# A change to a kernel

A Trainium2 kernel in raw Bass. Each change is traced through the code before it is run; then its result is given, and at the end why.

## The inputs

From the reference program:

~~~python
D_MODEL = 1024
BATCH = 1
SEQ = 256
DEPTH = 2
HEAD_DIM = 64
N_MIXERS = 4
N_HEADS = D_MODEL // (N_MIXERS * HEAD_DIM)
W_A = N_HEADS * HEAD_DIM
W_B = N_HEADS * HEAD_DIM
W_C = N_HEADS * HEAD_DIM
W_D = N_HEADS * HEAD_DIM
D_MIX = W_A + W_B + W_C + W_D
IN_COLS = 3 * W_A + 2 * W_B + 3 * W_C + 3 * W_D
MOBA_BLOCK = 256
MOBA_TOPK = 3
MOBA_Q_CHUNK = 32
SGU_CHUNK = 128
CONV_WIDTH = 3
DILATED_PATTERNS = ((128, 1), (512, 4), (2048, 16))
D_FF = 2816
N_EXPERTS = 8
TOP_K = 2
MOE_BLOCK = 256
N_DENSE = (DEPTH + 1) // 2
N_MOE = DEPTH // 2
RMS_EPS = 1e-6
LN_EPS = 1e-5
ATTN_SCALE = HEAD_DIM ** -0.5
kernel_name = 'hybrid_moba_sgu_conv_dilated_moe_block'
_drawn_inputs = setup_inputs
def setup_inputs(seed: int = 0) -> dict:
    key = jax.random.key(seed)
    ks = jax.random.split(key, 18)
    def nrm(k, shape, scale):
        return jax.random.normal(k, shape, jnp.float32) * scale
    return {
        'x': nrm(ks[0], (BATCH, SEQ, D_MODEL), 1.0),
        'g_mix': 1.0 + nrm(ks[1], (DEPTH, D_MODEL), 0.02),
        'w_in': nrm(ks[2], (DEPTH, D_MODEL, IN_COLS), D_MODEL ** -0.5),
        'sgu_ln_g': 1.0 + nrm(ks[3], (DEPTH, W_B), 0.02),
        'sgu_w': nrm(ks[4], (DEPTH, N_HEADS, SGU_CHUNK, SGU_CHUNK), SGU_CHUNK ** -0.5),
        'sgu_b': nrm(ks[5], (DEPTH, N_HEADS, SGU_CHUNK), 0.02),
        'conv_w': nrm(ks[6], (DEPTH, CONV_WIDTH, W_C), CONV_WIDTH ** -0.5),
        'w_out': nrm(ks[7], (DEPTH, D_MIX, D_MODEL), D_MIX ** -0.5),
        'g_ffn': 1.0 + nrm(ks[8], (DEPTH, D_MODEL), 0.02),
        'dense_w_gate': nrm(ks[9], (N_DENSE, D_MODEL, D_FF), D_MODEL ** -0.5),
        'dense_w_up': nrm(ks[10], (N_DENSE, D_MODEL, D_FF), D_MODEL ** -0.5),
        'dense_w_down': nrm(ks[11], (N_DENSE, D_FF, D_MODEL), D_FF ** -0.5),
        'router_w': nrm(ks[12], (N_MOE, D_MODEL, N_EXPERTS), D_MODEL ** -0.5),
        'moe_w_gate': nrm(ks[13], (N_MOE, N_EXPERTS, D_MODEL, D_FF), D_MODEL ** -0.5),
        'moe_w_up': nrm(ks[14], (N_MOE, N_EXPERTS, D_MODEL, D_FF), D_MODEL ** -0.5),
        'moe_w_down': nrm(ks[15], (N_MOE, N_EXPERTS, D_FF, D_MODEL), D_FF ** -0.5),
        'g_final': 1.0 + nrm(ks[16], (D_MODEL,), 0.02),
    }
def setup_inputs(seed=0):
    import zlib
    import numpy as np
    out = dict(_drawn_inputs(seed))
    spreads = {}
    factors = {'sgu_ln_g': 3.694, 'sgu_b': 3.52, 'g_final': 2.862}
    for name, (base, spread) in spreads.items():
        noise = np.random.default_rng([zlib.crc32(name.encode()), seed]).standard_normal(out[name].shape)
        drawn = base * np.exp(spread * noise) if base else spread * noise
        out[name] = __import__('jax').numpy.asarray(drawn.astype(out[name].dtype))
    for name, factor in factors.items():
        out[name] = (out[name] * factor).astype(out[name].dtype)
    return out
~~~

## The kernel

This version passes the check below. Parts that the changes do not touch are left out, as marked.

~~~python
from contextlib import ExitStack
import concourse.bass as bass
from concourse import mybir
P = 128
TOK = 256
T = TOK // P
D = 1024
KD = D // P
F = 2816
GC = F // 4
HC = GC // 2
UE = 4 * GC
NE = 8
H, DH = 4, 64
W = H * DH
RING = 3
FH = F // 2 // P
C_E, C_IOTA, C_MA, C_MD, C_U, C_ONE, C_CAUS, C_TIE = 0, 258, 386, 642, 898, 1026, 1154, 1282
C_ALL = C_TIE + 64
U_IN, U_OUT, U_DENSE, U_MOE = (0, 39), (11, 50), 15, 54
ORDER = (0, 1, 8, 9, 4, 3, 6, 7, 2, 10, 5)
DENSE = ([(w, 0, i) for i in range(4) for w in "gu"] + [("g", 1, 0), ("u", 1, 0), ("g", 1, 1), ("u", 1, 1),
# ... lines 23 to 25 left out
FAR = 1000.0
# ... lines 27 to 37 left out
def build(nc, x, g_mix, w_in, sgu_ln_g, sgu_w, sgu_b, conv_w, w_out, g_ffn, dense_w_gate, dense_w_up, dense_w_down,
          router_w, moe_w_gate, moe_w_up, moe_w_down, g_final, consts, out):
    f32, f32r, i32 = mybir.dt.float32, mybir.dt.float32r, mybir.dt.int32
    ALU, ACT, AX = mybir.AluOpType, mybir.ActivationFunctionType, mybir.AxisListType
    ctx = ExitStack()
    with ctx:
        def sb(name, shape, dt=f32, stack=ctx):
            return stack.enter_context(nc.sbuf_tensor(name, shape, dt))
        def sem(name):
            return ctx.enter_context(nc.semaphore(name))
        raw = sb("raw", [P, RING, UE])
        whi = sb("whi", [P, RING, UE], f32r)
        wlo = sb("wlo", [P, RING, UE], f32r)
        xs = sb("xs", [P, T, D])
        hThi = sb("hThi", [P, KD, TOK], f32r)
        hTlo = sb("hTlo", [P, KD, TOK], f32r)
        gain = sb("gain", [P, D])
        cst = sb("cst", [P, C_ALL])
        sgb = sb("sgb", [P, H])
        small = sb("small", [P, 64])
        rowsum = sb("rowsum", [P, 2, T, H])
        rinv = sb("rinv", [P, 2, T, H])
        negmax = sb("negmax", [P, 2, T, H])
        stats = sb("stats", [P, T, 8])
# ... lines 62 to 67 stand in the diff
        qkT = sb("qkT", [P, 2, 4, TOK], stack=mixer_stack)
        sc0 = sb("sc0", [P, 2, H, P], stack=mixer_stack)
        sc1 = sb("sc1", [P, 2, H, TOK], stack=mixer_stack)
        pT = sb("pT", [P, 3, H, P], stack=mixer_stack)
        zw1 = sb("zw1", [P, T, W], stack=mixer_stack)
        convb = sb("convb", [P, 3, W], stack=mixer_stack)
        lngb = sb("lngb", [P, W], stack=mixer_stack)
        sgw = sb("sgw", [P, H, P], stack=mixer_stack)
        sgm = sb("sgm", [P, H, P], stack=mixer_stack)
        mixer_stack.close()
        aThi = sb("aThi", [P, F], f32r)
        aTlo = sb("aTlo", [P, F], f32r)
        act_b = sb("act_b", [P, F])
        dense_stack = ExitStack()
        act2 = sb("act2", [P, F], stack=dense_stack)
        dense_stack.close()
        hhi = sb("hhi", [P, T, D], f32r)
        hlo = sb("hlo", [P, T, D], f32r)
        yb = sb("yb", [P, D])
        sel = sb("sel", [P, T, P], f32r)
        selT = sb("selT", [P, T, P], f32r)
        raw3 = sb("raw3", [P, UE])
        xg_ffn = act_b[:, 0:T * D].rearrange("p (t d) -> p t d", t=T)
        acts = [a[:].rearrange("p (t n) -> p t n", t=T) for a in (act_b, act2)]
        y_hi, y_lo = hThi[:, :, P:TOK], hTlo[:, :, P:TOK]
        aTf = z[:, 0, 0:KD * TOK].rearrange("p (k n) -> p k n", k=KD)
# ... lines 94 to 106 stand in the diff
        tp_filled, tp_hi, tp_lo = sem("tp_filled"), sem("tp_hi"), sem("tp_lo")
        act_step = sem("act_step")
        dve_step = sem("dve_step")
        z_ready, sgw_masked, gelu_done, conv_in = sem("z_ready"), sem("sgw_masked"), sem("gelu_done"), sem("conv_in")
        qk_filled, qk_ready = sem("qk_filled"), sem("qk_ready")
        sc_filled, sc_read, nm_ready, p_ready = sem("sc_filled"), sem("sc_read"), sem("nm_ready"), sem("p_ready")
        ln_var, ln_sd, vn_ready = sem("ln_var"), sem("ln_sd"), sem("vn_ready")
        sgT_filled, sgT_ready, sv_filled, cv_filled = sem("sgT_filled"), sem("sgT_ready"), sem("sv_filled"), sem("cv_filled")
        pT_filled, pT_ready, o_filled, y_ready = sem("pT_filled"), sem("pT_ready"), sem("o_filled"), sem("y_ready")
        x_ready = sem("x_ready")
        d_silu, d_mul, d_tf, d_thi, d_tlo, d_added = (sem("d_silu"), sem("d_mul"), sem("d_tf"), sem("d_thi"),
                                                      sem("d_tlo"), sem("d_added"))
        h_split, hTf_ready, lg_filled, lg_ready = sem("h_split"), sem("hTf_ready"), sem("lg_filled"), sem("lg_ready")
        ex_in, ex_ready, msk_ready, rk_filled, cnt_ready = (sem("ex_in"), sem("ex_ready"), sem("msk_ready"),
                                                            sem("rk_filled"), sem("cnt_ready"))
        sel0_ready = sem("sel0_ready")
        sel_ready = sem("sel_ready")
        t_filled = [sem("t_filled0"), sem("t_filled1")]
        t_freed = [sem("t_freed0"), sem("t_freed1")]
        a_hi = sem("a_hi")
        a_filled, a_freed = sem("a_filled"), sem("a_freed")
        g_filled, g_freed = sem("g_filled"), sem("g_freed")
        m_silu, m_mul, m_yhi, m_y = sem("m_silu"), sem("m_mul"), sem("m_yhi"), sem("m_y")
        c_filled, c_read = sem("c_filled"), sem("c_read")
        f_x, f_ss, f_v, f_sd, f_r, out_done, gainf_in = (sem("f_x"), sem("f_ss"), sem("f_v"), sem("f_sd"), sem("f_r"),
                                                         sem("out_done"), sem("gainf_in"))
        f_out = [sem("f_out0"), sem("f_out1")]
        f_step = sem("f_step")
        slot_moved = sem("slot_moved")
        def raw_slot(n):
            m = n - U_MOE
            s = m % (RING + 1) if m >= 0 else n % RING
            count = n // RING + 1 if m < 0 else m // (RING + 1) + 1 + (U_MOE // RING if s < RING else 0)
# ... lines 140 to 142 left out
        def tp_bank(q, b):
            return (2 if q == 3 else 4) + tp_group(q, b)
        gather_bank = (2, 3, 0, 1)
        block = ctx.enter_context(nc.Block())
        x_t = x[0].rearrange("(t p) d -> p t d", p=P)
# ... lines 148 to 153 left out
        def _(sp):
            def load(n, src, off, block_unit=False):
                s, slot, _ = raw_slot(n)
                if n - U_MOE == RING:
                    sp.wait_ge(y_ready, 14)
                else:
                    sp.wait_ge(lo_ready, off + (n - (RING if n - U_MOE < RING else RING + 1) + 1))
                sp.dma_start(blk(slot) if block_unit else slot, src).then_inc(raw_in[s], 16)
            def gain_load(src, q):
                if q:
                    sp.wait_ge(xg_ready, 4 * q)
                sp.dma_start(gain[:], src.partition_broadcast(P)).then_inc(gain_in, 16)
            def column_load(n, w, rows, c0, width):
                v = w.rearrange("(k p) n -> p k n" if rows == KD else "(p k) n -> p k n", p=P)[:, :, c0:c0 + width]
                s = n % RING
                if n >= RING:
                    sp.wait_ge(lo_ready, n - RING + 1)
                dst = raw[:, s, 0:rows * width].rearrange("p (k n) -> p k n", k=rows)
                sp.dma_start(dst, v).then_inc(raw_in[s], 16)
            def mixer_constants(l):
                if l:
                    sp.wait_ge(y_ready, l * 7)
                sp.dma_start(convb[:], conv_w[l].partition_broadcast(P)).then_inc(mixc_in, 16)
                sp.dma_start(lngb[:], sgu_ln_g[l].partition_broadcast(P)).then_inc(mixc_in, 16)
                sp.dma_start(sgb[:], sgu_b[l].rearrange("g t -> t g"), allow_slow_non_contiguous=True).then_inc(mixc_in, 16)
            def mixer_sgu(l):
                sp.dma_start(sgw[:], sgu_w[l].rearrange("g t s -> t g s")).then_inc(sgw_in, 16)
            def w_in_loads(l, a, b):
                for i in range(a, b):
                    column_load(U_IN[l] + i, w_in[l], KD, ORDER[i] * W, W)
# ... lines 184 to 194 stand in the diff
            gain_load(g_ffn[0], 1)
            w_out_loads(0)
            for i, (kind, half, g) in enumerate(DENSE):
                if kind == "d":
                    rows = slice(half * FH * P, (half + 1) * FH * P)
                    column_load(U_DENSE + i, dense_w_down[0][rows], FH, g * 256, 256)
                else:
                    w = {"g": dense_w_gate, "u": dense_w_up}[kind][0]
                    column_load(U_DENSE + i, w, KD, half * 2 * GC + g * HC, HC)
# ... lines 204 to 211 left out
            sp.dma_start(wr[:], router_w[0].rearrange("(k p) e -> p k e", p=P)).then_inc(wr_in, 16)
# ... lines 213 to 227 left out
            sp.wait_ge(xg_ready, 16)
            sp.dma_start(gain[:], g_final.partition_broadcast(P)).then_inc(gainf_in, 16)
            sp.wait_ge(cnt_ready, 1)
# ... lines 231 to 234 left out
            for t in range(T):
                sp.wait_ge(f_out[t], 1)
                sp.dma_start(out_t[:, t, :], xg_ffn[:, t, :]).then_inc(out_done, 16)
            sp.wait_ge(out_done, 16 * T)
        @block.scalar
        def _(act):
            def split(n, off=0, rounds=0):
                s, (rs, slot, count) = n % RING, raw_slot(n)
                act.wait_ge(raw_in[rs], 16 * count + rounds * 16)
                if n >= RING:
                    act.wait_ge(unit_used, off + (n - RING + 1))
                nc.scalar.activation(whi[:, s, :], slot, ACT.Copy).then_inc(hi_ready, 1)
            def split_w(n, width):
                s = n % RING
                act.wait_ge(raw_in[s], 16 * (n // RING + 1))
                if n >= RING:
                    act.wait_ge(unit_used, n - RING + 1)
                nc.scalar.activation(whi[:, s, 0:width], raw[:, s, 0:width], ACT.Copy).then_inc(hi_ready, 1)
            def hi_part(q, b):
                act.wait_ge(tp_filled, 4 * q + b + 1)
# ... lines 255 to 276 stand in the diff
                        split_w(U_IN[l] + i, KD * 256)
                    m = i - 3
                    act.wait_ge(unit_used, U_IN[l] + m + 1)
                    if m == 0:
                        act.wait_ge(rs_ready, 2 * l + 1)
                    for t in range(T):
                        nc.scalar.activation(z[:, t, ORDER[m] * W:(ORDER[m] + 1) * W], ps[:, m % 2, t * W:(t + 1) * W],
                                             ACT.Copy, scale=small[:, 6 + t:7 + t]).then_inc(z_ready, 1)
                    if i in (5, 7):
                        a = (i - 5) // 2
                        act.wait_ge(qk_filled, 2 * l + a + 1)
                        nc.scalar.activation(qkT[:, a, :, :].rearrange("p b n -> p (b n)"),
                                             ps[:, 2:4, :].rearrange("p b n -> p (b n)"),
                                             ACT.Copy).then_inc(qk_ready, 1)
# ... lines 291 to 294 left out
                    if i == 9:
                        act.wait_ge(ln_var, l + 1)
                        nc.scalar.activation(small[:, 10:12], small[:, 8:10], ACT.Sqrt).then_inc(ln_sd, 1)
                    if i in (9, 10):
                        a = i - 9
                        for t, sc in ((0, sc0), (1, sc1)):
                            act.wait_ge(nm_ready, 4 * l + 2 * a + t + 1)
                            for h in range(H):
                                nc.scalar.activation(sc[:, a, h, :], sc[:, a, h, :], ACT.Exp,
                                                     bias=negmax[:, a, t, h:h + 1],
                                                     accum_out=rowsum[:, a, t, h:h + 1]).then_inc(p_ready, 1)
                    if i == 10:
                        act.wait_ge(sgT_filled, l + 1)
                        nc.scalar.activation(sgw[:].rearrange("p g t -> p (g t)"), ps[:, 2, :], ACT.Copy).then_inc(sgT_ready, 1)
                    if i in (11, 12):
                        for j in range(3):
                            act.wait_ge(pT_filled, 6 * l + 3 * (i - 11) + j + 1)
                            nc.scalar.activation(pT[:, j, :, :].rearrange("p h n -> p (h n)"), ps[:, 3 + j, :],
                                                 ACT.Copy).then_inc(pT_ready, 1)
                hi_part(3 * l + 1, 0)
                split_w(U_OUT[l] + 2, KD * 256)
                for b in range(1, 4):
# ... lines 317 to 322 stand in the diff
                    n = U_DENSE + i
                    split_w(n, KD * 256 if i >= 24 else UE)
                    kind, half, g = DENSE[i - 3]
                    if kind == "g":
                        act.wait_ge(unit_used, n - 2)
                        if i == 3:
                            act.wait_ge(rs_ready, 2)
                        for t in range(T):
                            nc.scalar.activation(acts[half][:, t, g * HC:(g + 1) * HC], ps[:, t, 0:HC], ACT.Silu,
                                                 scale=small[:, 6 + t:7 + t]).then_inc(d_silu, 1)
                    uses = {12: (0, 1), 13: (2, 3), 14: (4, 5), 22: range(6, 12)}.get(i, ())
                    for u in uses:
                        t, j = divmod(u % 6, 3)
                        m = min(4, FH - 4 * j)
                        act.wait_ge(d_tf, u + 1)
# ... lines 338 to 346 stand in the diff
            dense()
# ... lines 348 to 364 stand in the diff
                nc.scalar.activation(dst, ps[:, gather_bank[part], :].rearrange("p (k n) -> p k n", k=4),
                                     ACT.Copy).then_inc(g_freed, 1)
            def expert(base, off, rounds, uses, use_off, k, k0, last):
                use = uses
                for i in range(5, 29):
                    if not (last and i >= U_EXPERT):
                        split(base + i, off, rounds)
# ... lines 372 to 377 left out
                    if i == 7:
                        for t in range(T):
                            b = use % 2
                            act.wait_ge(t_filled[b], use_off + (use // 2 + 1))
                            nc.scalar.activation(selT[:, t, :], ps[:, 6 + b, 0:P], ACT.Copy).then_inc(t_freed[b], 1)
                            use += 1
                    for j in {12: (0,), 13: (1,), 14: (2,), 20: (3, 4), 21: (5,)}.get(i, ()):
                        half, jj = divmod(j, 3)
# ... lines 386 to 394 left out
                        nc.scalar.activation(aThi[:, c0:c0 + m * P], ps[:, bank, 0:m * P], ACT.Copy).then_inc(a_hi, 1)
                    if not last and 22 <= i < 26:
                        gather_copy(k * 4 + (4 * k0 + i - 17), i - 22)
                    if i == 26:
                        act.wait_ge(unit_used, off + (base + U_EXPERT))
                        nc.scalar.activation(y_hi, ps[:, 4:6, :].rearrange("p b (k n) -> p (b k) n", n=P), ACT.Copy).then_inc(m_yhi, 1)
            def experts(p):
                base, uses = U_MOE + p * NE * U_EXPERT, p * PASS_USES
                if p:
                    for i in range(3):
                        split(base + i)
                for k in range(4):
                    gather_copy(4 * NE * p + k + 1, k)
                for i in range(3, 5):
                    split(base + i)
                with act.Fori(0, NE - 1) as e:
                    nc.scalar.activation(small[:, 31:32], small[:, 30:31], ACT.Silu).then_inc(act_step, 1)
                    expert(base, e * U_EXPERT, e * (U_EXPERT // (RING + 1)), uses, e * (T_USES // 2), e, NE * p, False)
                e = NE - 1
                expert(base + e * U_EXPERT, 0, 0, uses + e * T_USES, 0, e, NE * p, True)
            experts(0)
            act.wait_ge(cnt_ready, 1)
# ... lines 417 to 419 left out
            nc.scalar.activation(small[:, 31:32], small[:, 30:31], ACT.Sqrt).then_inc(act_step, 1)
            for t in range(T):
# ... lines 422 to 424 left out
                nc.scalar.activation(yb[:], xs[:, t, :], ACT.Square, accum_out=small[:, 16 + t:17 + t]).then_inc(f_ss, 1)
            act.wait_ge(f_v, 1)
            nc.scalar.activation(small[:, 20:22], small[:, 18:20], ACT.Sqrt).then_inc(f_sd, 1)
            act.wait_ge(f_r, 1)
            act.wait_ge(xg_ready, 4 * 4 + 2)
            nc.scalar.activation(xg_ffn[:, 1, :], xg_ffn[:, 1, :], ACT.Copy, scale=small[:, 25:26]).then_inc(f_out[1], 1)
        @block.vector
        def _(dve):
            steps = [0]
            def link(ins):
                steps[0] += 1
                ins.then_inc(dve_step, 1)
                dve.wait_ge(dve_step, steps[0])
            def split(n, off=0, width=UE):
                s, (_, slot, _) = n % RING, raw_slot(n)
                dve.wait_ge(hi_ready, off + (n + 1))
                nc.vector.tensor_tensor(wlo[:, s, 0:width], slot[:, 0:width], whi[:, s, 0:width].bitcast(f32),
                                        ALU.subtract).then_inc(lo_ready, 1)
            def inverse_root(v, sd, r, t1, step, done=None):
                step(nc.vector.reciprocal(r, sd))
                step(nc.vector.tensor_tensor(t1, r, r, ALU.mult))
                step(nc.vector.scalar_tensor_tensor(t1, t1, -0.5, v, ALU.mult, ALU.mult))
                last = nc.vector.scalar_tensor_tensor(r, t1, 1.5, r, ALU.add, ALU.mult)
                if done is None:
                    step(last)
                else:
                    last.then_inc(done, 1)
# ... lines 452 to 457 stand in the diff
            def norm(q, tq):
# ... lines 459 to 466 stand in the diff
                dve.wait_ge(tp_hi, 4 * q + b + 1)
                g = tp_group(q, b)
                nc.vector.tensor_tensor(hTlo[:, 2 * g:2 * g + 2, :],
                                        ps[:, tp_bank(q, b), :].rearrange("p (k n) -> p k n", k=2),
                                        hThi[:, 2 * g:2 * g + 2, :].bitcast(f32),
                                        ALU.subtract).then_inc(tp_lo, 1)
# ... lines 473 to 476 left out
            def mixer(l, xg):
# ... lines 478 to 481 left out
                def scores(a):
                    for t, sc in ((0, sc0), (1, sc1)):
                        wd = P * (t + 1)
                        mask = masks[a][:, TOK - wd:TOK].unsqueeze(1).to_broadcast([P, 2, wd])
                        for par in range(2):
                            dve.wait_ge(sc_filled, 8 * l + 4 * a + 2 * t + par + 1)
                            nc.vector.scalar_tensor_tensor(
                                sc[:, a, par::2, :], ps[:, 4 + 2 * t + par, 0:2 * wd].rearrange("p (h n) -> p h n", h=2),
                                float(DH) ** -0.5, mask, ALU.mult, ALU.add).then_inc(sc_read, 1)
                        dve.wait_ge(sc_read, 8 * l + 4 * a + 2 * t + 2)
                        link(nc.vector.tensor_reduce(negmax[:, a, t, :], sc[:, a, :, :], op=ALU.max, axis=AX.X))
                        nc.vector.tensor_scalar(negmax[:, a, t, :], negmax[:, a, t, :], -1.0, None,
                                                ALU.mult).then_inc(nm_ready, 1)
                def attention_out(a):
# ... lines 496 to 498 left out
                    for t in range(T):
                        c0 = 3 * a * W
                        nc.vector.tensor_tensor(per_head(ymix[:, t, c0:c0 + W]), per_head(ps[:, (6, 1)[a], t * W:(t + 1) * W]),
                                                heads(rinv[:, a, t, :]), ALU.mult).then_inc(y_ready, 1)
# ... lines 503 to 547 left out
                for j in range(4):
# ... lines 549 to 552 left out
                    nc.vector.tensor_tensor(xs[:, :, sl], ps[:, j, :].rearrange("p (t n) -> p t n", t=T), xs[:, :, sl],
                                            ALU.add).then_inc(x_ready, 1)
                    dve.wait_ge(x_ready, 4 * l + j + 1)
                    gained(2 * l + 1, xg, j)
            def dense():
                for i in range(3, 27):
# ... lines 559 to 561 left out
                    kind, half, g = DENSE[i - 3]
                    if kind == "u":
                        dve.wait_ge(d_silu, 8 * half + 2 * g + 2)
                        dve.wait_ge(unit_used, n - 2)
                        for t in range(T):
                            a = acts[half][:, t, g * HC:(g + 1) * HC]
                            nc.vector.scalar_tensor_tensor(a, ps[:, 2 + t, 0:HC], small[:, 6 + t:7 + t], a,
                                                           ALU.mult, ALU.mult).then_inc(d_mul, 1)
                    uses = {12: (0, 1), 13: (2, 3), 14: (4, 5), 22: range(6, 12)}.get(i, ())
                    for u in uses:
# ... lines 572 to 576 left out
                        nc.vector.tensor_tensor(lo, ps[:, T_BANK[u], 0:m * P].rearrange("p (c n) -> p c n", c=m),
                                                hi.bitcast(f32), ALU.subtract).then_inc(d_tlo, 1)
                    if kind == "d":
                        dve.wait_ge(unit_used, n - 2)
                        sl = slice(g * 256, (g + 1) * 256)
                        if half:
                            dve.wait_ge(d_added, 4 * half)
                        nc.vector.tensor_tensor(xs[:, :, sl], ps[:, 6 + g % 2, :].rearrange("p (t n) -> p t n", t=T),
                                                xs[:, :, sl], ALU.add).then_inc(d_added, 1)
                        if half:
# ... lines 587 to 599 stand in the diff
            dense()
            norm(2, 3)
# ... lines 602 to 613 stand in the diff
                                             ALU.mult))
            above = yb[:, 0:T * NE * NE].rearrange("p (t e f) -> p t e f", t=T, e=NE)
            tied = yb[:, T * NE * NE:2 * T * NE * NE].rearrange("p (t e f) -> p t e f", t=T, e=NE)
            other = logit.unsqueeze(2).to_broadcast([P, T, NE, NE])
            own = logit.unsqueeze(3).to_broadcast([P, T, NE, NE])
            lower = cst[:, C_TIE:C_TIE + NE * NE].rearrange("p (e f) -> p e f", e=NE)
            link(nc.vector.tensor_tensor(above, other, own, ALU.is_gt))
            link(nc.vector.tensor_tensor(tied, other, own, ALU.is_equal))
# ... lines 622 to 645 stand in the diff
                bank, done = (j - 3, a_freed) if j in (3, 4) else (6 + use % 2, t_freed[use % 2])
                dve.wait_ge(a_hi, seen)
                c0 = (half * FH + 4 * jj) * P
                nc.vector.tensor_tensor(aTlo[:, c0:c0 + m * P], ps[:, bank, 0:m * P],
                                        aThi[:, c0:c0 + m * P].bitcast(f32), ALU.subtract).then_inc(done, 1)
            def combine_add(bank, part, e, done):
                t, half = divmod(part, 2)
                xpart = xs[:, t, half * 512:(half + 1) * 512]
                nc.vector.scalar_tensor_tensor(xpart, ps[:, bank, :], gate[:, t, bass.ds(e, 1)], xpart,
                                               ALU.mult, ALU.add).then_inc(done, 1)
            def expert(base, off, uses, use_off, e, k, k0, last):
                use = uses
                for i in range(5, 29):
# ... lines 659 to 662 left out
                    if i in (6, 10, 14, 18):
# ... lines 664 to 667 left out
                        nc.vector.tensor_tensor(a, ps[:, 2:4, 0:HC], a, ALU.mult).then_inc(m_mul, 1)
# ... lines 669 to 673 left out
                    if i == 26:
                        dve.wait_ge(m_yhi, k + (k0 + 1))
                        nc.vector.tensor_tensor(y_lo, ps[:, 4:6, :].rearrange("p b (k n) -> p (b k) n", n=P), y_hi.bitcast(f32),
                                                ALU.subtract).then_inc(m_y, 1)
                    if i == 27:
                        for part in range(2):
                            dve.wait_ge(t_filled[use % 2], use_off + (use // 2 + 1))
                            combine_add(6 + use % 2, part, e, t_freed[use % 2])
                            use += 1
                    if i == 28:
                        for part in (2, 3):
                            dve.wait_ge(c_filled, k * 2 + (2 * k0 + part - 1))
# ... lines 686 to 692 stand in the diff
                    split(base + i)
                with dve.Fori(0, NE - 1) as e:
# ... lines 695 to 702 stand in the diff
                dve.wait_ge(slot_moved, 1)
                experts(1)
                for b in range(2):
                    dve.wait_ge(t_freed[b], PASS_USES)
                dve.wait_ge(c_read, 4 * NE)
            for b in range(2):
                dve.wait_ge(t_freed[b], PASS_USES // 2)
            nc.vector.tensor_copy(small[:, 22:24], small[:, 6:8]).then_inc(f_x, 1)
            dve.wait_ge(c_read, 2 * NE)
            nc.vector.tensor_copy(small[:, 28:30], small[:, 6:8]).then_inc(f_x, 1)
# ... lines 713 to 718 left out
            for t in range(T):
                nc.vector.tensor_tensor(xg_ffn[:, t, :], xs[:, t, :], gain[:], ALU.mult).then_inc(xg_ready, 1)
            dve.wait_ge(f_ss, 2)
            nc.vector.tensor_scalar(small[:, 18:20], small[:, 16:18], 1.0 / D, 1e-6, ALU.mult, ALU.add).then_inc(f_v, 1)
# ... lines 723 to 726 left out
            nc.vector.tensor_scalar(xg_ffn[:, 0, :], xg_ffn[:, 0, :], small[:, 24:25], None, ALU.mult).then_inc(f_out[0], 1)
        @block.tensor
        def _(pe):
            def mm(out_ap, lhsT, rhs, start, stop):
                return nc.tensor.matmul(out_ap, lhsT, rhs, start=start, stop=stop)
            def block_unit(n, kh, banks, tiles, off=0):
                s = n % RING
                pe.wait_ge(lo_ready, off + (n + 1))
                for k in range(4):
                    kk = 4 * kh + k
                    first, lastk = kk == 0, kk == KD - 1
# ... lines 738 to 791 left out
            def mixer(l):
# ... lines 793 to 885 left out
                for i in range(4):
# ... lines 887 to 890 left out
                    if l and i == 2:
                        pe.wait_ge(wr_in, 16)
                        pe.wait_ge(x_ready, 4 * l + 2)
# ... lines 894 to 899 left out
            def dense():
                hi_v, lo_v = (w[:].rearrange("p (c n) -> p c n", n=TOK) for w in (aThi, aTlo))
                def columns(u):
                    half, v = divmod(u, 6)
                    t, j = divmod(v, 3)
                    if u == 0 or u == 6:
                        pe.wait_ge(d_mul, 8 * half + 8)
# ... lines 907 to 911 left out
                for i, (kind, half, g) in enumerate(DENSE):
# ... lines 913 to 918 left out
                    if kind == "u":
                        if pair:
                            pe.wait_ge(d_mul, 2 * pair)
                        column_unit(n, KD, HC, x_hi, x_lo, lambda t: ps[:, 2 + t, 0:HC])
                    if kind == "d":
                        if pair >= 2:
                            pe.wait_ge(d_added, pair - 1)
                        column_unit(n, FH, 256, lambda c, t: hi_v[:, c, t * P:(t + 1) * P],
                                    lambda c, t: lo_v[:, c, t * P:(t + 1) * P],
                                    lambda t: ps[:, 6 + g % 2, t * 256:(t + 1) * 256],
                                    lambda t, j: None if j else pe.wait_ge(d_tlo, 6 * half + 3 * t + 3))
                        if half and g:
# ... lines 931 to 937 stand in the diff
            dense()
# ... lines 939 to 952 stand in the diff
            def read(use, use_off):
                pe.wait_ge(t_freed[use % 2], use_off + (use // 2 + 1))
            def gather(part):
                h = (hhi, hlo)[part // 2]
                for k in range(4):
                    for t in range(T):
                        ins = mm(ps[:, gather_bank[part], k * P:(k + 1) * P], h[:, t, (4 * (part % 2) + k) * P:(4 * (part % 2) + k + 1) * P], sel[:, t, :],
                                 t == 0, t == 1)
                ins.then_inc(g_filled, 1)
            def combine(bank, part, done):
                t, half = divmod(part, 2)
                for y, first in ((y_hi, True), (y_lo, False)):
                    ins = mm(ps[:, bank, :], selT[:, t, :], y[:, 4 * half:4 * half + 4, :], first, not first)
                ins.then_inc(done, 1)
            def a_columns(j, use, use_off):
                half, jj = divmod(j, 3)
                if j in (3, 4):
                    bank, done = j - 3, a_filled
                else:
                    bank, done = 6 + use % 2, t_filled[use % 2]
# ... lines 973 to 976 left out
                ins.then_inc(done, 1)
            def moe_unit(i, base, off, uses, use_off):
# ... lines 979 to 983 left out
                else:
                    half, uu = divmod(i - 16, 4)
# ... lines 986 to 988 left out
            def expert(base, off, uses, use_off, k, k0, last):
                use = uses
                for i in range(2, 24 if last else 26):
# ... lines 992 to 1005 left out
                    if i == 4:
                        for t in range(T):
                            room(use, use_off)
                            nc.tensor.transpose(ps[:, 6 + use % 2, 0:P], sel[:, t, :].bitcast(f32), ident).then_inc(t_filled[use % 2], 1)
# ... lines 1010 to 1017 left out
                    if not last and 19 <= i < 23:
                        if i == 19:
                            pe.wait_ge(sel_ready, k * 2 + (2 * k0 + 4))
# ... lines 1021 to 1023 left out
                    if i == 25 or (last and i == 23):
                        pe.wait_ge(m_y, k + (k0 + 1))
                        for part in range(2):
                            room(use, use_off)
                            combine(6 + use % 2, part, t_filled[use % 2])
                            use += 1
                        for part in (2, 3):
                            combine(2 + part, part, c_filled)
            def experts(p):
# ... lines 1033 to 1038 stand in the diff
                    moe_unit(i, base, 0, 0, 0)
                with pe.Fori(0, NE - 1) as e:
                    expert(base, e * U_EXPERT, uses, e * (T_USES // 2), e, NE * p, False)
# ... lines 1042 to 1047 stand in the diff
_INS = ['x', 'g_mix', 'w_in', 'sgu_ln_g', 'sgu_w', 'sgu_b', 'conv_w', 'w_out', 'g_ffn', 'dense_w_gate', 'dense_w_up',
        'dense_w_down', 'router_w', 'moe_w_gate', 'moe_w_up', 'moe_w_down', 'g_final']
_OUTS = [((1, 256, 1024), 'float32')]
def _constants(np):
    c = np.zeros((P, C_ALL), np.float32)
    s = np.arange(P)[:, None]
    m = np.arange(258)[None, :]
    c[:, C_E:C_E + 258] = s == m - 2
    j = np.arange(P)[None, :]
    c[:, C_IOTA:C_IOTA + P] = j
# ... lines 1058 to 1084 left out
~~~

## The check

Each version is built for the chip and then run in the instruction-level simulator with its race detector on. The run must end, and the outputs must be finite and agree with the reference within bounds. A version can fail by a data race, a semaphore race, a deadlock, NaN or inf, wrong values, a read of memory that it has not written, or a refusal by the build. The simulator fills memory that was never written with NaN and refuses most reads of bytes that still belong to an earlier tile.

## Change 1, to the kernel above

~~~diff
--- before.py
+++ after.py
@@ -62,6 +62,8 @@
         rt = sb("rt", [P, 16, T, NE])
         cnt = sb("cnt", [P, 1], i32)
         wr = sb("wr", [P, KD, NE])
+        tri = sb("tri", [P, 2, P], f32r)
+        chosen = sb("chosen", [P, T, NE], f32r)
         mixer_stack = ExitStack()
         z = sb("z", [P, T, F], stack=mixer_stack)
         ymix = sb("ymix", [P, T, D], stack=mixer_stack)
@@ -94,13 +96,13 @@
         ps = ctx.enter_context(nc.psum_tensor("ps", [P, 8, 512], f32))
         ident = cst[:, C_E + 2:C_E + 2 + P]
         iota = cst[:, C_IOTA:C_IOTA + P]
-        upper = cst[:, C_U:C_U + P]
-        ones = cst[:, C_ONE:C_ONE + P]
         masks = [cst[:, C_MA:C_MA + TOK], cst[:, C_MD:C_MD + TOK]]
         raw_in = [sem(f"raw_in{i}") for i in range(RING + 1)]
         hi_ready, lo_ready = sem("hi_ready"), sem("lo_ready")
         unit_used = sem("unit_used")
-        x_in, cst_in, gain_in, wr_in = sem("x_in"), sem("cst_in"), sem("gain_in"), sem("wr_in")
+        x_in = [sem("x_in0"), sem("x_in1")]
+        e_in, cst_in, gain_in, wr_in = sem("e_in"), sem("cst_in"), sem("gain_in"), sem("wr_in")
+        tri_ready = sem("tri_ready")
         mixc_in, sgw_in = sem("mixc_in"), sem("sgw_in")
         ss_ready, v_ready, sd_ready, rs_ready = sem("ss_ready"), sem("v_ready"), sem("sd_ready"), sem("rs_ready")
         xg_ready, warm = sem("xg_ready"), sem("warm")
@@ -184,11 +186,14 @@
             def w_out_loads(l):
                 for i in range(4):
                     column_load(U_OUT[l] + i, w_out[l], KD, i * 256, 256)
-            sp.dma_start(xs[:], x_t).then_inc(x_in, 16)
+            sp.dma_start(cst[:, 0:C_IOTA], consts[:, 0:C_IOTA]).then_inc(e_in, 16)
             gain_load(g_mix[0], 0)
-            w_in_loads(0, 0, 1)
-            sp.dma_start(cst[:], consts).then_inc(cst_in, 16)
-            w_in_loads(0, 1, 3)
+            for half in range(2):
+                cols = slice(half * D // 2, (half + 1) * D // 2)
+                sp.dma_start(xs[:, :, cols], x_t[:, :, cols]).then_inc(x_in[half], 16)
+            w_in_loads(0, 0, 2)
+            sp.dma_start(cst[:, C_IOTA:C_ALL], consts[:, C_IOTA:C_ALL]).then_inc(cst_in, 16)
+            w_in_loads(0, 2, 3)
             mixer_sgu(0)
             mixer_constants(0)
             w_in_loads(0, 3, 11)
@@ -255,22 +260,35 @@
                 g = tp_group(q, b)
                 nc.scalar.activation(hThi[:, 2 * g:2 * g + 2, :],
                                      ps[:, tp_bank(q, b), :].rearrange("p (k n) -> p k n", k=2), ACT.Copy).then_inc(tp_hi, 1)
-            def norm(q, tq, done, count, left, part=hi_part):
+            def root_table():
                 act.wait_ge(warm, 1)
                 nc.scalar.activation(small[:, 31:32], small[:, 30:31], ACT.Sqrt).then_inc(act_step, 1)
+            def squares(q, piece, cols):
+                for t in range(T):
+                    if q or piece or t:
+                        act.wait_ge(ss_ready, 4 * q + 2 * piece + t)
+                    c = 32 * piece + t
+                    nc.scalar.activation(yb[:, cols], xs[:, t, cols], ACT.Square, accum_out=small[:, c:c + 1]).then_inc(ss_ready, 1)
+            def root(q):
+                act.wait_ge(v_ready, q + 1)
+                nc.scalar.activation(small[:, 4:6], small[:, 2:4], ACT.Sqrt).then_inc(sd_ready, 1)
+            def norm(q, tq, done, count, left, first=0, part=hi_part, between=lambda: None):
+                root_table()
+                act.wait_ge(done, count - 1)
+                squares(q, 0, slice(0, 3 * D // 4))
                 if left:
                     act.wait_ge(unit_used, left)
-                for b in range(3):
+                for b in range(first, 3):
                     part(tq, b)
+                between()
                 act.wait_ge(done, count)
-                for t in range(T):
-                    if t or q:
-                        act.wait_ge(ss_ready, 2 * q + t)
-                    nc.scalar.activation(yb[:], xs[:, t, :], ACT.Square, accum_out=small[:, t:t + 1]).then_inc(ss_ready, 1)
-                    if t == 0:
-                        part(tq, 3)
-                act.wait_ge(v_ready, q + 1)
-                nc.scalar.activation(small[:, 4:6], small[:, 2:4], ACT.Sqrt).then_inc(sd_ready, 1)
+                squares(q, 1, slice(3 * D // 4, D))
+                part(tq, 3)
+                root(q)
+            def aTf_part(q, b):
+                act.wait_ge(tp_filled, 4 * q + b + 1)
+                nc.scalar.activation(aTf[:, 2 * b:2 * b + 2, :],
+                                     ps[:, tp_bank(q, b), :].rearrange("p (k n) -> p k n", k=2), ACT.Copy).then_inc(hTf_ready, 1)
             def mixer(l):
                 for i in range(3, 14):
                     if i < 13:
@@ -317,6 +335,8 @@
                     hi_part(3 * l + 1, b)
                 split_w(U_OUT[l] + 3, KD * 256)
                 for j in range(2):
+                    if l and j:
+                        aTf_part(5, 0)
                     split(U_OUT[l] + 4 + j)
             def dense():
                 for i in range(3, 26):
@@ -338,9 +358,15 @@
                         dst = aThi[:].rearrange("p (c n) -> p c n", n=TOK)[:, 4 * j:4 * j + m, t * P:(t + 1) * P]
                         nc.scalar.activation(dst, ps[:, T_BANK[u], 0:m * P].rearrange("p (c n) -> p c n", c=m),
                                              ACT.Copy).then_inc(d_thi, 1)
-            norm(0, 0, x_in, 16, 0)
-            for n in range(3):
+            root_table()
+            for b in range(4):
+                hi_part(0, b)
+            for n in range(2):
                 split_w(n, KD * 256)
+            squares(0, 0, slice(0, 3 * D // 4))
+            squares(0, 1, slice(3 * D // 4, D))
+            root(0)
+            split_w(2, KD * 256)
             mixer(0)
             norm(1, 2, x_ready, 4, U_OUT[0] + 4)
             split(U_DENSE + 2)
@@ -348,17 +374,12 @@
             norm(2, 3, d_added, 8, U_DENSE + 20)
             split_w(U_IN[1] + 2, KD * 256)
             mixer(1)
-            def aTf_part(q, b):
-                act.wait_ge(tp_filled, 4 * q + b + 1)
-                nc.scalar.activation(aTf[:, 2 * b:2 * b + 2, :],
-                                     ps[:, tp_bank(q, b), :].rearrange("p (k n) -> p k n", k=2), ACT.Copy).then_inc(hTf_ready, 1)
-            norm(3, 5, x_ready, 8, 0, part=aTf_part)
+            norm(3, 5, x_ready, 8, 0, first=1, part=aTf_part, between=lambda: split(U_MOE + 2))
             act.wait_ge(rs_ready, 4)
             for t in range(T):
                 nc.scalar.activation(hhi[:, t, :], xg_ffn[:, t, :], ACT.Copy, scale=small[:, 6 + t:7 + t]).then_inc(h_split, 1)
             act.wait_ge(ex_in, 1)
             nc.scalar.activation(rt[:, 5, :, :], rt[:, 4, :, :], ACT.Exp).then_inc(ex_ready, 1)
-            split(U_MOE + 2)
             def gather_copy(count, part):
                 act.wait_ge(g_filled, count)
                 dst = (hThi, hTlo)[part // 2][:, 4 * (part % 2):4 * (part % 2) + 4, 0:P]
@@ -452,6 +473,8 @@
             def gained(q, xg, b):
                 if b == 0:
                     dve.wait_ge(gain_in, 16 * (q + 1))
+                if q == 0:
+                    dve.wait_ge(x_in[b // 2], 16)
                 sl = slice(b * 256, (b + 1) * 256)
                 nc.vector.tensor_tensor(xg[:, :, sl], xs[:, :, sl], gain[:, sl].unsqueeze(1).to_broadcast([P, T, 256]),
                                         ALU.mult).then_inc(xg_ready, 1)
@@ -459,8 +482,12 @@
                 if tq is not None:
                     for b in range(4):
                         lo_part(tq, b)
-                dve.wait_ge(ss_ready, 2 * q + 2)
-                nc.vector.tensor_scalar(small[:, 2:4], small[:, 0:2], 1.0 / D, 1e-6, ALU.mult, ALU.add).then_inc(v_ready, 1)
+                if q == 0:
+                    for n in range(2):
+                        split(n, width=KD * 256)
+                dve.wait_ge(ss_ready, 4 * q + 4)
+                link(nc.vector.tensor_tensor(small[:, 2:4], small[:, 0:2], small[:, 32:34], ALU.add))
+                nc.vector.tensor_scalar(small[:, 2:4], small[:, 2:4], 1.0 / D, 1e-6, ALU.mult, ALU.add).then_inc(v_ready, 1)
                 dve.wait_ge(sd_ready, q + 1)
                 inverse_root(small[:, 2:4], small[:, 4:6], small[:, 6:8], small[:, 12:14], link, rs_ready)
             def lo_part(q, b):
@@ -587,13 +614,12 @@
                             dve.wait_ge(d_added, 4 + g + 1)
                             gained(2, ymix, g)
             nc.vector.memset(small[:, 30:31], 1.0).then_inc(warm, 1)
-            dve.wait_ge(x_in, 16)
             for b in range(4):
                 gained(0, ymix, b)
             norm(0, 0)
-            for n in range(3):
-                split(n, width=KD * 256)
+            split(2, width=KD * 256)
             dve.wait_ge(cst_in, 16)
+            nc.vector.tensor_copy(tri[:], cst[:, C_U:C_U + 2 * P].rearrange("p (j n) -> p j n", j=2)).then_inc(tri_ready, 1)
             mixer(0, xg_ffn)
             norm(1, 2)
             split(U_DENSE + 2)
@@ -602,12 +628,8 @@
             split(U_IN[1] + 2, width=KD * 256)
             mixer(1, xg_ffn)
             norm(3, None)
-            dve.wait_ge(h_split, 2)
+            logit, order, _, far, ex0, ex1, gate, slot, vmax, den = (rt[:, j, :, :] for j in range(10))
             dve.wait_ge(rs_ready, 4)
-            for t in range(T):
-                nc.vector.scalar_tensor_tensor(hlo[:, t, :], xg_ffn[:, t, :], small[:, 6 + t:7 + t],
-                                               hhi[:, t, :].bitcast(f32), ALU.mult, ALU.subtract).then_inc(h_split, 1)
-            logit, order, mask, far, ex0, ex1, gate, slot, vmax, den = (rt[:, j, :, :] for j in range(10))
             dve.wait_ge(lg_filled, 1)
             for t in range(T):
                 link(nc.vector.tensor_scalar(logit[:, t, :], ps[:, t, 0:NE], small[:, 6 + t:7 + t], None,
@@ -622,24 +644,30 @@
             link(nc.vector.tensor_tensor(tied, tied, lower.unsqueeze(1).to_broadcast([P, T, NE, NE]), ALU.mult))
             link(nc.vector.tensor_tensor(above, above, tied, ALU.add))
             link(nc.vector.tensor_reduce(order, above, op=ALU.add, axis=AX.X))
-            nc.vector.tensor_scalar(mask, order, 1.5, None, ALU.is_lt).then_inc(msk_ready, 1)
+            nc.vector.tensor_scalar(chosen[:], order, 1.5, None, ALU.is_lt).then_inc(msk_ready, 1)
             link(nc.vector.tensor_reduce(vmax[:, :, 0], logit, op=ALU.max, axis=AX.X))
             nc.vector.tensor_tensor(ex0, logit, vmax[:, :, 0:1].to_broadcast([P, T, NE]), ALU.subtract).then_inc(ex_in, 1)
+            dve.wait_ge(msk_ready, 1)
+            mask = chosen[:].bitcast(f32)
+            link(nc.vector.tensor_scalar(far, mask, -FAR, FAR, ALU.mult, ALU.add))
+            dve.wait_ge(rk_filled, 1)
+            link(nc.vector.tensor_tensor(slot, ps[:, 4, 0:T * NE].rearrange("p (t e) -> p t e", t=T), far, ALU.add))
+            def select(e):
+                for t in range(T):
+                    nc.vector.tensor_scalar(sel[:, t, :], iota, slot[:, t, bass.ds(e, 1)], None,
+                                            ALU.is_equal).then_inc(sel_ready, 1)
+            select(0)
+            dve.wait_ge(h_split, 2)
+            for t in range(T):
+                nc.vector.scalar_tensor_tensor(hlo[:, t, :], xg_ffn[:, t, :], small[:, 6 + t:7 + t],
+                                               hhi[:, t, :].bitcast(f32), ALU.mult, ALU.subtract).then_inc(h_split, 1)
             dve.wait_ge(ex_ready, 1)
-            dve.wait_ge(msk_ready, 1)
             link(nc.vector.tensor_tensor(gate, ex1, mask, ALU.mult))
             link(nc.vector.tensor_reduce(den[:, :, 0], gate, op=ALU.add, axis=AX.X))
             link(nc.vector.reciprocal(den[:, :, 1], den[:, :, 0]))
             link(nc.vector.tensor_tensor(gate, gate, den[:, :, 1:2].to_broadcast([P, T, NE]), ALU.mult))
-            link(nc.vector.tensor_scalar(far, mask, -FAR, FAR, ALU.mult, ALU.add))
-            dve.wait_ge(rk_filled, 1)
-            link(nc.vector.tensor_tensor(slot, ps[:, 2, 0:T * NE].rearrange("p (t e) -> p t e", t=T), far, ALU.add))
-            link(nc.vector.tensor_reduce(vmax[:, 0, 1:2], ps[:, 2, T * NE:(T + 1) * NE], op=ALU.max, axis=AX.X))
+            link(nc.vector.tensor_reduce(vmax[:, 0, 1:2], ps[:, 4, T * NE:(T + 1) * NE], op=ALU.max, axis=AX.X))
             nc.vector.tensor_copy(cnt[:], vmax[:, 0, 1:2]).then_inc(cnt_ready, 1)
-            def select(e):
-                for t in range(T):
-                    nc.vector.tensor_scalar(sel[:, t, :], iota, slot[:, t, bass.ds(e, 1)], None,
-                                            ALU.is_equal).then_inc(sel_ready, 1)
             def a_lo(j, use, seen):
                 half, jj = divmod(j, 3)
                 m = min(4, FH - 4 * jj)
@@ -686,7 +714,8 @@
                             combine_add(2 + part, part, e, c_read)
             def experts(p):
                 base, uses = U_MOE + p * NE * U_EXPERT, p * PASS_USES
-                select(0)
+                if p:
+                    select(0)
                 for i in range(0 if p else 2, 3):
                     split(base + i)
                 for i in range(3, 5):
@@ -695,8 +724,8 @@
                     expert(base, e * U_EXPERT, uses, e * (T_USES // 2), e, e, NE * p, False)
                 e = NE - 1
                 expert(base + e * U_EXPERT, 0, uses + e * T_USES, 0, e, e, NE * p, True)
+            experts(0)
             dve.wait_ge(cnt_ready, 1)
-            experts(0)
             most = dve.value_load(cnt[0:1, 0:1], min_val=0, max_val=TOK)
             with dve.If(most > P):
                 nc.vector.tensor_scalar(slot, slot, -float(P), None, ALU.add).then_inc(slot_moved, 1)
@@ -931,7 +960,7 @@
                             x_transposes(3, 2, g - 1, ymix)
                     for u in {9: (0, 1), 10: (2, 3), 11: (4, 5), 19: range(6, 12)}.get(i, ()):
                         columns(u)
-            pe.wait_ge(cst_in, 16)
+            pe.wait_ge(e_in, 16)
             for b in range(4):
                 x_transposes(0, 0, b, ymix)
             mixer(0)
@@ -939,14 +968,15 @@
             x_transposes(3, 2, 3, ymix)
             mixer(1)
             pe.wait_ge(msk_ready, 1)
-            m0, m1 = rt[:, 2, 0, :], rt[:, 2, 1, :]
-            mm(ps[:, 2, 0:NE], upper, m0, True, True)
-            mm(ps[:, 2, NE:2 * NE], ones, m0, True, False)
-            mm(ps[:, 2, NE:2 * NE], upper, m1, False, True)
-            mm(ps[:, 2, 2 * NE:3 * NE], ones, m0, True, False)
-            mm(ps[:, 2, 2 * NE:3 * NE], ones, m1, False, True).then_inc(rk_filled, 1)
-            pe.wait_ge(h_split, 4)
-            pe.wait_ge(cnt_ready, 1)
+            pe.wait_ge(tri_ready, 1)
+            upper, ones = tri[:, 0, :], tri[:, 1, :]
+            m0, m1 = chosen[:, 0, :], chosen[:, 1, :]
+            mm(ps[:, 4, 0:NE], upper, m0, True, True)
+            mm(ps[:, 4, NE:2 * NE], ones, m0, True, False)
+            mm(ps[:, 4, NE:2 * NE], upper, m1, False, True)
+            mm(ps[:, 4, 2 * NE:3 * NE], ones, m0, True, False)
+            mm(ps[:, 4, 2 * NE:3 * NE], ones, m1, False, True).then_inc(rk_filled, 1)
+            pe.wait_ge(h_split, 2)
             def room(use, use_off):
                 if use >= 2:
                     pe.wait_ge(t_freed[use % 2], use_off + use // 2)
@@ -1033,6 +1063,8 @@
                 base, uses = U_MOE + p * NE * U_EXPERT, p * PASS_USES
                 pe.wait_ge(sel_ready, 2 * NE * p + 2)
                 for k in range(4):
+                    if k == 2 and not p:
+                        pe.wait_ge(h_split, 4)
                     gather(k)
                 pe.wait_ge(g_freed, 4 * NE * p + 4)
                 for i in range(2):
@@ -1042,6 +1074,7 @@
                 e = NE - 1
                 expert(base + e * U_EXPERT, 0, uses + e * T_USES, 0, e, NE * p, True)
             experts(0)
+            pe.wait_ge(cnt_ready, 1)
             most = pe.value_load(cnt[0:1, 0:1], min_val=0, max_val=TOK)
             with pe.If(most > P):
                 experts(1)
~~~

### Trace

1. Hunks, in order.
- Buffers `tri` (f32r, 1024 B) and `chosen` (f32r, 64 B) are added below `mixer_stack`.
- `upper`/`ones` leave `cst`; `x_in` becomes two semaphores; `e_in` and `tri_ready` appear.
- SP: `cst` comes in two parts, `xs` in two column halves, and unit 2 is loaded after the second part.
- ACT: `norm` squares in pieces of 768 and 256 columns, with sums in `small` 0:2 and 32:34 and `ss_ready` rising by 4 per norm.
- ACT: `aTf_part(5, 0)` moves into `mixer(1)`, `split(U_MOE + 2)` into `norm(3)`, and the startup is reordered.
- DVE: `gained` waits on the `x_in` halves; `norm` adds the two sums and splits units 0 and 1; `tri` is copied; `chosen` replaces `rt[:, 2]`; `select(0)` and `hlo` move; ranks are read from bank 4.
- PE: `e_in` replaces `cst_in`, ranks go to bank 4 in f32r, `h_split` is waited at 2 and then 4, and `cnt_ready` after `experts(0)`.

2. Space. Common buffers, in words per partition: 25344 (raw, whi, wlo) + 2048 xs + 4096 hT + 1024 gain + 1346 cst + 4 + 64 + 64 + 256 rt + 1 cnt + 64 wr + 272 new = 34583. The mixer set is 5632+2048+2048+1024+2048+1536+512+768+256+512+512 = 16896. The later set is 8448+4096+1024+512+2816 = 16896. The total is 51479 words = 205916 B. The Trainium skill's SBUF page leaves about 208 KiB, so about 6,900 B remain.

3. Startup data. `C_IOTA` is 258, so the first part covers exactly the 258 columns of `C_E`, including `ident` at 2:130. PE waits `e_in`. `gained(0, ymix, b)` uses `x_in[b // 2]`: b = 0, 1 read columns 0:512, b = 2, 3 read 512:1024. Does ACT square `xs` without any wait on `x_in`? `hi_part(0, 3)` waits for `tp_filled` 4, from a transpose of the fourth `gained` result, made after DVE waited on both halves. The load is therefore ordered transitively.

4. Startup cycle? ACT passes `warm`, four `hi_part`s, splits 0 and 1 (`hi_ready` 2), then squares (`ss_ready` 4). DVE passes four `gained`, four `lo_part`s, splits 0 and 1, then waits `ss_ready` 4 and raises `v_ready`. ACT runs `root(0)` and only then splits unit 2; DVE reaches `split(2)` after `inverse_root`. SP loads 0, 1 and 2 with no slot wait. Nothing is circular.

5. `ss_ready`. For q=0 the squares wait nothing, 1, 2, 3; for q=1: 4, 5, 6, 7; for q=3: 12 to 15. DVE waits 4q+4: 4, 8, 12, 16. ACT alone increments and each square waits for its predecessor, which also orders reuse of `yb`. DVE adds `small[:, 0:2]` and `small[:, 32:34]` through `link` before scaling in place. The next norm rewrites the sums after ACT has passed `v_ready`, so the reads are finished. Columns 32 and 33 lie inside 64 and no printed line uses them otherwise.

6. Early squares of 0:768. `norm(1)` waits `x_ready` 3 and `norm(3)` waits 7. DVE waits `x_ready` 4l+j+1 after each add, so 3 means columns 0:768 are final; the fourth add writes only 768:1024. In `norm(2)`, `d_added` 7 is half 1, g=2, with the same serial wait before g=3. Does ACT withhold something those counts need? `d_added` 7 needs unit 37, while ACT's dense loop has already split through unit 40. For `norm(1)` unit 14 is split earlier too.

7. `yb` aliases mixer memory. By the offsets, `yb` is at words 12544:13568 of the overlay, over the last 256 words of `sc1` and the first 768 of `pT`. At `x_ready` 3 attention has been consumed by the output projection. At q=0 DVE passes `ss_ready` 4 before it writes `sc1`. `sel` at 13568:13824 covers `pT` words too, but `select(0)` follows the logits, later still.

8. `aTf_part(5, 0)` between splits of 54 and 55. It waits `tp_filled` 21. Could the transpose need unit 55, or a DVE step that waits for its split? ACT's split of 54 already needs `unit_used` 52. PE's transpose lines and the start of DVE's j loop are left out, so the exact cycle cannot be checked. The visible need is `gained(3, xg, 0)`, which follows `x_ready` 5 and only unit 50; the dense part transposes g-1 after unit g. `aTf` overwrites `z`, whose mixer readers precede `x_ready` 5. No printed line closes a cycle, though a residual risk stays.

9. `split(U_MOE + 2)`, n=56: slot 2, `unit_used` 54, that is unit 53 used. Unit 53 was split on ACT before this point. SP's load needs `lo_ready` 54, a DVE split of unit 53 whose `hi_ready` is already given. The wait stands before `x_ready` 8 but does not depend on it. `whi` slot 2 is free once unit 53 is used.

10. Rank operands. `C_U:C_U+256` holds upper then ones, 898 and 1026, so `tri[:, 0]` and `tri[:, 1]` match. DVE writes `tri` after `cst_in`; PE waits `tri_ready`. `chosen` is written as f32r by `is_lt`, and PE and DVE both wait `msk_ready`. Both operands are f32r in SBUF with values 0 or 1, and the output is fp32. The three groups in bank 4 run one after another; by the Trainium skill's PSUM page a later `first_mm` clears bits and not data, so closed groups keep their values.

11. Bank 4 before the ranks. `aTf_part(5, b)` reads banks 4 to 7. `msk_ready` follows `rs_ready`, which follows ACT's `root(3)` after `part(5, 3)`. The reads have ended. Logit banks 0 and 1 are read through `link` before `msk_ready`, so gathers into 2, 3, 0, 1 are clear.

12. Bank 4 after the ranks. PE no longer waits `cnt_ready`, and DVE reads the totals late with `tensor_reduce` on bank 4. Can a PE write race it? Gathers use banks 0 to 3 and early transposes 6 and 7. Bank 4 is written by the down projection and the combine, which need `lo_ready` beyond unit 56; DVE splits 56 only after that read, in program order, the read being linked. Units 54 and 55 are the only ones already split. Their PE bank lines are left out; up is read from 2:4, and no printed line puts either in bank 4.

13. `h_split`. DVE waits 2 before its own two increments, so 2 can only be ACT's pair. PE gathers parts 0 and 1 from `hhi` after 2, and parts 2 and 3 from `hlo` after 4. Does ACT's expert Silu overwrite `act_b`, which `xg_ffn` aliases, while DVE builds `hlo`? The first expert unit waits `g_freed` 4, behind `h_split` 4, so `hlo` is complete.

14. Routing cycles. DVE gives `ex_in` and `msk_ready` before waiting `rk_filled`; PE answers without `cnt_ready`. ACT writes `hhi` before it waits `ex_in`. `select(0)` gives `sel_ready` 2 once for pass 0, and pass 1 keeps its call under `if p`, so the counts are unchanged. `gate` is linked before any `combine_add`. PE, ACT and DVE each wait `cnt_ready` 1 before loading `cnt`.

15. Weighing. No printed line yields a fault. The riskiest new access is DVE's late read of bank 4 against expert matmuls, closed by DVE's `split(base + i)` of unit 56 following the linked `tensor_reduce`. Next is the early `aTf_part(5, 0)`, with partly unseen lines. A pass is expected.

Verdict before the run: it passes the check (chance of passing: 86 in 100).

### Result

The version passed the check.

## Why change 1 passed

A near version failed with a semaphore race:

~~~text
SemaphoreRace: DVE (I-1719) waits for semaphore $107 x_in >= 16, which can be met by SP (I-54) (incremented it to 16) and also by SP (I-55) (incremented it to 32): on hardware the wait may pass after either.
~~~

From that version to this one:

~~~diff
--- before.py
+++ after.py
@@ -101,5 +101,6 @@
         hi_ready, lo_ready = sem("hi_ready"), sem("lo_ready")
         unit_used = sem("unit_used")
-        x_in, e_in, cst_in, gain_in, wr_in = sem("x_in"), sem("e_in"), sem("cst_in"), sem("gain_in"), sem("wr_in")
+        x_in = [sem("x_in0"), sem("x_in1")]
+        e_in, cst_in, gain_in, wr_in = sem("e_in"), sem("cst_in"), sem("gain_in"), sem("wr_in")
         tri_ready = sem("tri_ready")
         mixc_in, sgw_in = sem("mixc_in"), sem("sgw_in")
@@ -190,5 +191,5 @@
             for half in range(2):
                 cols = slice(half * D // 2, (half + 1) * D // 2)
-                sp.dma_start(xs[:, :, cols], x_t[:, :, cols]).then_inc(x_in, 16)
+                sp.dma_start(xs[:, :, cols], x_t[:, :, cols]).then_inc(x_in[half], 16)
             w_in_loads(0, 0, 2)
             sp.dma_start(cst[:, C_IOTA:C_ALL], consts[:, C_IOTA:C_ALL]).then_inc(cst_in, 16)
@@ -474,5 +475,5 @@
                     dve.wait_ge(gain_in, 16 * (q + 1))
                 if q == 0:
-                    dve.wait_ge(x_in, 16 * (b // 2 + 1))
+                    dve.wait_ge(x_in[b // 2], 16)
                 sl = slice(b * 256, (b + 1) * 256)
                 nc.vector.tensor_tensor(xg[:, :, sl], xs[:, :, sl], gain[:, sl].unsqueeze(1).to_broadcast([P, T, 256]),
~~~

Change 1 turns one `xs` load into two DMAs, and nothing waits between issuing them. `gained(0, ymix, b)` must know which half has landed: b = 0, 1 read columns 0:512 and b = 2, 3 read 512:1024. `then_inc(x_in[half], 16)` with `dve.wait_ge(x_in[b // 2], 16)` ties each wait to one DMA.

The near version put both increments on one `x_in` and waited for `16 * (b // 2 + 1)`. Its message names DVE I-1719 waiting for 16, with SP I-54 and I-55 both able to meet it. The wait is likely that of the first half, since only b = 0, 1 wait for 16. The Trainium skill's DMA page gives the rule: completion is not FIFO per issuing engine, and two DMAs in flight that share a semaphore can fill each other's count. A value of 16 could then stand with columns 0:512 incomplete. That outcome on a chip is not run.

ACT's squares have no `x_in` wait. `hi_part(0, 3)` comes first and needs `tp_filled` 4, hence all four `gained` results and both halves. The rank totals in bank 4 are protected separately: DVE's linked `tensor_reduce` precedes its split of unit 56, and the later expert units wait on such splits.

The trace in hindsight. The forecast was right. Step 3 decided the changed input path: it matched `x_in[b // 2]` to the columns and ordered ACT's squares through `tp_filled` 4. It never asked why the two DMAs need separate semaphores, which is what the near run tests. The space sum (205916 B), the `ss_ready` series and the overlay offsets recount correctly. Steps 8 and 12 rested partly on left-out PE lines; step 8 also did not weigh the printed `pe.wait_ge(x_ready, 4 * l + 2)`, which is 6 in `mixer(1)`. The pass settles that the early `aTf_part(5, 0)` closes no cycle in the simulator, and that it reports no conflict on bank 4.

To carry over. When one load is split into DMAs that are in flight together and consumers wait for the parts separately, check that each part has its own semaphore, because a shared count does not say which DMA has landed.
